# A change to a kernel

A Trainium2 kernel in Tile. Each change is traced through the code before it is run; then its result is given, and at the end why.

## The inputs

From the reference program:

~~~python
D_MODEL = 1024
BATCH = 1
SEQ = 256
DEPTH = 1
GRID_W = 64
CTX_LEN = 256
N_MIXERS = 3
MIX_SHORTCONV = 0
MIX_HYENA = 1
MIX_ATTN = 2
CONV_W = 3
EPS = 1e-6
HY_ORDER = 2
HY_EMB = 33
HY_BANDS = (HY_EMB - 1) // 2
HY_FILTER_HIDDEN = 64
HY_FAST_DECAY = 0.3
HY_SLOW_DECAY = 1.5
HY_TARGET = 1e-2
HEAD_DIM = 128
N_Q_HEADS = D_MODEL // HEAD_DIM
N_KV_HEADS = 2
Q_PER_KV = N_Q_HEADS // N_KV_HEADS
AXIS_DIM = HEAD_DIM // 2
ROPE_THETA = 10000.0
Q_BLOCK = 128
N_EXPERTS = 16
EC_CAPACITY_FACTOR = 2
D_EXPERT = D_MODEL
POOL_WIDTH = D_MODEL // 2
POOL_WINDOWS = (2, 4, 8, 16)
POOL_GROUPS = len(POOL_WINDOWS)
POOL_GROUP_DIM = POOL_WIDTH // POOL_GROUPS
HEAD_DIM_2 = 64
ATTN_WIDTH = D_MODEL - POOL_WIDTH
ATTN_HEADS = ATTN_WIDTH // HEAD_DIM_2
MIX_WIDTH = POOL_WIDTH + ATTN_WIDTH
MOBA_BLOCK = 256
MOBA_TOPK = 3
Q_CHUNK = 128
MEM_LEN = 256
XATTN_HEADS = 4
XATTN_HEAD_DIM = D_MODEL // XATTN_HEADS
D_FF = 2816
CONV_WIDTH = 3
_drawn_inputs = setup_inputs
def setup_inputs(seed=0):
    out = dict(first_inputs(seed))
    for name, value in second_inputs(seed + 1).items():
        if name != "x":
            out[name + "_2"] = value
    return out
def setup_inputs(seed=0):
    import zlib
    import numpy as np
    out = dict(_drawn_inputs(seed))
    spreads = {}
    factors = {'ada_b': 3.322,
     'norm_g': 3.599,
     'q_norm_g_2': 5.714,
     'k_norm_g_2': 5.043,
     'norm_xattn_g_2': 5.977,
     'norm_mem_g_2': 4.188,
     'xq_norm_g_2': 5.873,
     'xk_norm_g_2': 6.696,
     'conv_b_2': 64.0,
     'pool_scale_2': 8.0,
     'norm_ffn_g_2': 8.0}
    for name, (base, spread) in spreads.items():
        noise = np.random.default_rng([zlib.crc32(name.encode()), seed]).standard_normal(out[name].shape)
        drawn = base * np.exp(spread * noise) if base else spread * noise
        out[name] = jnp.asarray(drawn.astype(out[name].dtype))
    for name, factor in factors.items():
        out[name] = (out[name] * factor).astype(out[name].dtype)
    return out
~~~

## The kernel

This version passes the check below. Parts that the changes do not touch are left out, as marked.

~~~python
from contextlib import ExitStack
import concourse.bass as bass
import concourse.tile as tile
from concourse import mybir
from concourse._compat import with_exitstack
from concourse.bass import ds, ts
F32 = mybir.dt.float32
F32R = mybir.dt.float32r
BF16 = mybir.dt.bfloat16
AF = mybir.ActivationFunctionType
ALU = mybir.AluOpType
AX = mybir.AxisListType
PSUM = bass.MemoryType.PSUM
P = 128
S = 256
D = 1024
KT = D // P
NE = 16
CAP = 32
DFF = 2816
NF = DFF // P
EPS = 1e-6
POOL_WINDOWS = (2, 4, 8, 16)
VECS = [
# ... lines 25 to 38 left out
VOFF = {}
# ... lines 40 to 43 left out
NVEC = _n
COFF = {"ident": 0, "iota": 128, "cos": 160, "sin": 288, "inv": 416, "mask": 480}
NCONST = 608
class Pipe:
    def __init__(self, lag):
        self.lag = lag
        self.q = []
        self.due = []
    def add(self, prep, pe, post=None):
        got = prep() if prep else None
        self.q.append([pe, post, got])
        if len(self.q) > 1:
            self._ready(self.q[-2])
        while len(self.q) > self.lag:
            self._pop()
    def _ready(self, e):
        if e[2] is not None and e[2][-1] is not None:
            e[2][-1]()
            e[2] = (*e[2][:-1], None)
    def job(self, fn, *a):
        self.add(None, lambda: fn(*a))
    def later(self, n, fn, *a):
        self.due.append([n, fn, a])
    def _pop(self):
        self._ready(self.q[0])
        pe, post, got = self.q.pop(0)
        if got is None:
            pe()
        else:
            pe(*got[:-1])
        due, self.due = self.due, []
        for d in due:
            d[0] -= 1
        self.due = [d for d in due if d[0] > 0]
        if post:
            post()
        for d in due:
            if d[0] <= 0:
                d[1](*d[2])
    def flush(self):
        while self.q:
            self._pop()
        while self.due:
            due, self.due = self.due, []
            for d in due:
                d[1](*d[2])
@with_exitstack
def dit_blocks_kernel(
# ... lines 92 to 113 left out
    outT: bass.AP,
    dbg=None,
):
    nc = tc.nc
    mm = nc.tensor.matmul
    ctx.enter_context(tc.manual_schedule())
    cp = ctx.enter_context(tc.tile_pool(name="cp", bufs=1))
    wr = ctx.enter_context(tc.tile_pool(name="wr", bufs=5))
    sp = ctx.enter_context(tc.tile_pool(name="sp", bufs=3))
    pacc = ctx.enter_context(tc.tile_pool(name="pacc", bufs=4, space=PSUM))
    pb = ctx.enter_context(tc.tile_pool(name="pb", bufs=4, space=PSUM))
    sm = ctx.enter_context(tc.tile_pool(name="sm", bufs=2))
    pipe = Pipe(3)
    vec = cp.tile([P, NVEC], F32, name="vec")
    nc.scalar.dma_start(vec, vecs)
    resid = cp.tile([P, KT, S], F32, name="resid")
    nc.sync.dma_start(resid, xT)
    con = cp.tile([P, 480], F32, name="con")
    nc.scalar.dma_start(con, consts[:, 0:480])
    poolw = cp.tile([P, 4, P], F32, name="poolw")
    qkg = cp.tile([P, 4, 64], F32, name="qkg")
    def V(name, i=0, n=1):
        o = VOFF[name] + i
        return vec[:, o : o + n]
    def C(name, n, i=0):
        o = COFF[name] + i
        return con[:, o : o + n]
    gg = cp.tile([P, 2], F32, name="gg")
    nc.gpsimd.tensor_mul(gg, V("xq_norm_g_2", 0, 2), V("xk_norm_g_2", 0, 2))
    ident = C("ident", P)
    ones = cp.tile([P, 1], F32, name="ones")
    nc.gpsimd.memset(ones, 1.0)
    half = cp.tile([P, 16], F32, name="half")
    nc.gpsimd.memset(half, -0.5)
    identb = cp.tile([P, P], BF16, name="identb")
    nc.gpsimd.tensor_copy(identb, ident)
    maskb = cp.tile([P, P], BF16, name="maskb")
    def actA(n):
        return cp.tile([P, 2, KT, S], F32R, tag="actA", name=n)
    def actB(n):
        return cp.tile([P, 2, KT, S], F32R, tag="actB", name=n)
    def f(ap):
        return ap.bitcast(F32)
    uid = [0]
    def nm(s):
        uid[0] += 1
        return f"{s}_{uid[0]}"
    extra = []
    nload = [0]
    def load(src, pieces=1, cols=False):
        nload[0] += 1
        pool = extra[0] if extra and nload[0] % 6 == 0 else wr
        t = pool.tile([P, 4096], F32, tag=f"w_{pool.name}", name=nm("w"))
        t = t.rearrange("p (a b) -> p a b", b=src.shape[2])[:, 0 : src.shape[1]]
        n = src.shape[2 if cols else 1] // pieces
        for i in range(pieces):
            sl = (slice(None), slice(None), ts(i, n)) if cols else (slice(None), ts(i, n))
            nc.sync.dma_start(t[sl], src[sl])
        return t
    def load_cols(w, c0, pieces=1, cols=False):
        return load(w[:, c0 : c0 + 512].rearrange("(k p) n -> p k n", p=P), pieces, cols)
    def load_rows(w, r0, n=512, pieces=1):
        return load(w[r0 : r0 + n, :].rearrange("(k p) n -> p k n", p=P), pieces)
    def split_w(wap):
        a, b = wap.shape[1], wap.shape[2]
        hi = sp.tile([P, a, b], F32R, tag="whi", name=nm("whi"), bufs=4)
        lo = sp.tile([P, a, b], F32R, tag="wlo", name=nm("wlo"))
        nc.scalar.copy(hi, wap)
        return hi, lo, lambda: nc.vector.tensor_sub(lo, wap, f(hi))
    def bank(pool, n="b"):
        return pool.tile([P, 512], F32, tag=pool.name, name=nm(n))
    def products(ps, hi, lo, act, ks, k0, first, last, **kw):
        for part in (ks[:-1], ks[-1:]):
            for k in part:
                mm(ps, hi[:, k], act[:, 0, k0 + k], start=(first and k == ks[0]), stop=False, **kw)
                mm(ps, hi[:, k], act[:, 1, k0 + k], start=False, stop=False, **kw)
            for k in part:
                mm(ps, lo[:, k], act[:, 0, k0 + k], start=False, stop=(last and k == ks[-1]), **kw)
    def proj_chan(w, act, post, pool=None):
        pool = pool or pb
        box = []
        def pe(hi, lo):
            box.append(bank(pool)[:, 0:S])
            products(box[0], hi, lo, act, range(KT), 0, True, True)
        pipe.add(lambda: split_w(w), pe, lambda: post(box[0]))
    def proj_part(w, act, banks, ms, k0, post=None):
        n = w.shape[1]
        out = lambda m: banks[m % 4][:, ts(m // 4, S)]
        def pe(hi, lo):
            for i, m in enumerate(ms):
                products(
                    out(m), hi[:, :, ts(i, P)], lo[:, :, ts(i, P)], act, range(n), k0, k0 == 0 and m < 4, k0 + n == KT, skip_group_check=True
                )
        def fin():
            for m in ms:
                post(m, out(m))
        pipe.add(lambda: split_w(w), pe, fin if post else None)
    def proj_tok(w, act, post, pool=None):
        pool = pool or pb
        pss = []
        def piece(k2):
            def pe(hi, lo):
                if k2 == 0:
                    pss.extend(bank(pool) for _ in range(2))
                for i in range(2):
                    k = 2 * k2 + i
                    for t in range(2):
                        mm(pss[t], act[:, 0, k, ts(t, P)], hi[:, i], start=(k == 0), stop=False)
                        mm(pss[t], act[:, 1, k, ts(t, P)], hi[:, i], start=False, stop=False)
                for i in range(2):
                    k = 2 * k2 + i
                    for t in range(2):
                        mm(pss[t], act[:, 0, k, ts(t, P)], lo[:, i], start=False, stop=(k == KT - 1))
            def fin():
                if k2 == KT // 2 - 1:
                    for t in range(2):
                        post(t, pss[t])
            pipe.add(lambda: split_w(w[:, 2 * k2 : 2 * k2 + 2]), pe, fin)
        return [lambda k2=k2: piece(k2) for k2 in range(KT // 2)]
    def square(src):
        sq = sm.tile([P, S], F32, tag="sq", name=nm("sq"))
        nc.scalar.activation(sq, src, AF.Square)
        return sq
    def add_square(total, src, first):
        if first:
            nc.scalar.activation(total, src, AF.Square)
        else:
            nc.gpsimd.tensor_add(total, total, square(src))
    def sum_sq(ssp, sq, first=True, last=True):
        for t in range(2):
            mm(ssp[:, t : t + 1], sq[:, ts(t, P)], ones, start=(first and t == 0), stop=last, skip_group_check=True)
    def rstd_of(ss, scale, n):
        a = sm.tile([P, n], F32, tag=f"rs_a{n}", name=nm("rsa"))
        nc.vector.tensor_scalar(a, ss, scale, EPS, ALU.mult, ALU.add)
        r = sm.tile([P, n], F32, tag=f"rs_r{n}", name=nm("rsr"))
        nc.gpsimd.tensor_tensor(r, a, half[:, 0:n], ALU.pow)
        return r
    def bcast_cols(ps, r):
        for t in range(2):
            mm(ps[:, ts(t, P)], r[:, t : t + 1].to_broadcast([P, P]), ident, start=True, stop=True)
    def rstd_bcast(r):
        ps = bank(pb)
        bcast_cols(ps[:, 0:S], r)
        rb = sm.tile([P, S], F32, tag="rb", name=nm("rb"), bufs=1)
        nc.vector.tensor_copy(rb, ps[:, 0:S])
        return rb
    def split_act(act, k, src):
        nc.scalar.copy(act[:, 0, k], src)
        nc.vector.tensor_sub(act[:, 1, k], src, f(act[:, 0, k]))
    def split_scaled(act, k, src, col):
        nc.scalar.activation(act[:, 0, k], src, AF.Copy, scale=col)
        def low():
            nc.vector.scalar_tensor_tensor(act[:, 1, k], src, col, f(act[:, 0, k]), ALU.mult, ALU.subtract)
        return low
    mcol = cp.tile([P, 48], F32, name="mcol")
    siluc = cp.tile([P, 8], F32, name="siluc")
# ... lines 270 to 272 left out
    mo = moe.enter_context(tc.tile_pool(name="mo", bufs=1))
    with (
        tc.tile_pool(name="pa", bufs=1) as pa,
        tc.tile_pool(name="pa2", bufs=2) as pa2,
        tc.tile_pool(name="wx", bufs=1) as wx,
    ):
        extra.append(wx)
        def ada_load(g, q, pieces=1):
            return load(ada_w[256 * q : 256 * q + 256, 2048 * g : 2048 * g + 2048].rearrange("(k p) n -> p k n", p=P), pieces)
        ada_ps = {}
        rows = {}
        def ada_piece(g, q, w):
# ... lines 285 to 296 left out
            if q == 3:
                rows[g] = pa2.tile([P, 512], F32, tag="rows", name=nm("rows"), bufs=1)
                nc.vector.tensor_copy(rows[g], ada_ps[g])
        def ada_turn(g):
            tp = bank(pacc, "adat")
            for b in range(4):
                nc.tensor.transpose(tp[:, ts(b, P)], rows[g][:, ts(b, P)], ident)
            nc.vector.tensor_add(
                mcol[:, 16 * g : 16 * g + 16].rearrange("p (j b) -> p j b", b=4),
                tp.rearrange("p (b j r) -> p j b r", b=4, j=4)[:, :, :, 0],
                V("ada_b", 16 * g, 16).rearrange("p (j b) -> p j b", b=4),
            )
        w_ada = [ada_load(0, q, 1 + q // 3) for q in range(4)]
        w_c0 = load_cols(sc_w_in, 1024, pieces=4, cols=True)
        mask = pa.tile([P, P], F32, name="mask")
        rtr = pa.tile([P, KT, NE], F32, name="rtr")
        xn = f(actB("xn")[:, 0])
        tot = pa2.tile([P, S], F32, tag="tot", name="tot0")
        for k in range(KT):
            add_square(tot, resid[:, k], k == 0)
        ada_piece(0, 0, w_ada[0])
        ssp = bank(pb, "ss")
        sum_sq(ssp, tot)
        ada_piece(0, 1, w_ada[1])
# ... lines 321 to 326 left out
        gm = pa.tile([P, 8], F32, name="gm1")
        nc.vector.scalar_tensor_tensor(gm, mcol[:, SC1 : SC1 + 8], 1.0, V("norm_g", 0, 8), ALU.add, ALU.mult)
        h = actA("h")
        def norm1():
            tt = {}
            for k in range(KT + 2):
                if k < KT:
                    nc.scalar.activation(h[:, 0, k], xn[:, k], AF.Identity, scale=gm[:, k : k + 1], bias=mcol[:, SH1 + k : SH1 + k + 1])
                    tt[k] = pa2.tile([P, S], F32, tag="ht", name=nm("ht"), bufs=3)
                    nc.gpsimd.tensor_scalar(tt[k], xn[:, k], gm[:, k : k + 1], mcol[:, SH1 + k : SH1 + k + 1], ALU.mult, ALU.add)
                if k >= 2:
                    nc.vector.tensor_sub(h[:, 1, k - 2], tt[k - 2], f(h[:, 0, k - 2]))
# ... lines 339 to 341 left out
        def post_c(m, ps):
            cs[m] = pa2.tile([P, S], F32, tag="c", name=nm("c"), bufs=4)
            nc.scalar.copy(cs[m], ps)
        pads = [pa.tile([P, S + 2], F32, name=f"pad{i}") for i in range(2)]
# ... lines 346 to 348 left out
        def post_v(m, ps):
            p = pads[m % 2]
            nc.vector.tensor_mul(p[:, 1 : S + 1], cs[m], ps)
            y = pa2.tile([P, S], F32, tag="y", name=nm("y"), bufs=4)
            nc.vector.tensor_scalar_mul(y, p[:, 0:S], V("sc_conv", m))
            for j in range(1, 3):
                nc.vector.scalar_tensor_tensor(y, p[:, j : j + S], V("sc_conv", 8 * j + m), y, ALU.mult, ALU.add)
            ys[m] = y
        def post_b(m, ps):
            if not z:
                z.append(actB("z"))
            zt = pa2.tile([P, S], F32, tag="zt", name=nm("zt"))
            nc.vector.tensor_mul(zt, ys[m], ps)
            split_act(z[0], m, zt)
        gm2 = pa.tile([P, 8], F32, name="gm2")
        rg = pa.tile([P, KT, NE], F32, name="rg")
        lbias = pa.tile([P, NE], F32, name="lbias")
        tot = pa2.tile([P, S], F32, tag="tot", name="tot1")
        psums = {}
        def post_lat(m, ps):
            nc.vector.scalar_tensor_tensor(resid[:, m], ps, mcol[:, G1 + m : G1 + m + 1], resid[:, m], ALU.mult, ALU.add)
            if m < KT - 1:
                add_square(tot, resid[:, m], m == 0)
            else:
                psums["sq"] = square(resid[:, m])
        def lat_logits(m):
            if m == 0:
                psums["lg"] = bank(pacc, "lg")
            for t in range(2):
                mm(
                    psums["lg"][:, ts(t, NE)],
                    resid[:, m, ts(t, P)],
                    rg[:, m],
                    start=(m == 0 and t == 0),
                    stop=(m == KT - 1),
                    skip_group_check=True,
                )
        def router_gain():
            nc.vector.scalar_tensor_tensor(gm2, mcol[:, SC2 : SC2 + 8], 1.0, V("norm_g", 8, 8), ALU.add, ALU.mult)
            nc.vector.tensor_mul(rg, rtr, gm2.rearrange("p (k e) -> p k e", e=1).to_broadcast([P, KT, NE]))
            lb = bank(pacc, "lb")
            for k in range(KT):
                mm(lb[:, 0:NE], mcol[:, SH2 + k : SH2 + k + 1].to_broadcast([P, P]), rtr[:, k], start=(k == 0), stop=(k == KT - 1))
            nc.vector.tensor_copy(lbias, lb[:, 0:NE])
            nc.gpsimd.tensor_copy(maskb, mask)
        def lat_end():
            psums["ss"] = bank(pacc, "ss")
            sum_sq(psums["ss"], tot, True, False)
            sum_sq(psums["ss"], psums["sq"], False, True)
        n = 0
        for hf in range(2):
            for c0, post in ((1024, post_c), (2048, post_v), (0, post_b)):
                w = load_cols(sc_w_in, c0 + 512 * hf) if n else w_c0
                wa = ada_load((n - 1) // 4 + 1, (n - 1) % 4) if n else None
                for i in range(4):
                    m = 4 * hf + i
                    proj_chan(w[:, :, ts(i, P)], h, lambda ps, m=m, post=post: post(m, ps))
                    if n == 0 and i == 0:
                        norm1()
                        nc.scalar.dma_start(mask, consts[:, 480:608])
                        nc.scalar.dma_start(rtr, router.rearrange("(k p) e -> p k e", p=P))
                    if wa is not None and i == 2:
                        pipe.job(ada_piece, (n - 1) // 4 + 1, (n - 1) % 4, wa)
                        if n == 5:
                            pipe.job(ada_turn, 1)
                n += 1
        w_so = [load_cols(sc_w_out, 0)]
        wa = [ada_load(2, 1), ada_load(2, 2)]
        w_so.append(load_cols(sc_w_out, 512))
        wa.append(ada_load(2, 3))
        for m in range(KT):
            proj_chan(w_so[m // 4][:, :, ts(m % 4, P)], z[0], lambda ps, m=m: post_lat(m, ps))
            if m in (0, 2, 4):
                pipe.job(ada_piece, 2, 1 + m // 2, wa[m // 2])
            if m == 5:
                pipe.add(None, lambda: ada_turn(2), router_gain)
            if m == 6:
                for i in range(4):
                    pipe.job(lat_logits, i)
        for i in range(4, KT):
            pipe.job(lat_logits, i)
        pipe.job(lat_end)
        pipe.flush()
        extra.clear()
        if dbg: dbg("lat1", resid)
        rc = rstd_of(psums["ss"][:, 0:2], 1.0 / D, 2)
        logit = pa.tile([P, 2, NE], F32, name="logit")
        for t in range(2):
            nc.vector.scalar_tensor_tensor(logit[:, t], psums["lg"][:, ts(t, NE)], rc[:, t : t + 1], lbias, ALU.mult, ALU.add)
        rbp = bank(pb)
        bcast_cols(rbp[:, 0:S], rc)
        mx = pa.tile([P, 2], F32, name="mx")
        nc.vector.reduce_max(mx, logit, axis=AX.X)
        nmx = pa.tile([P, 2], F32, name="nmx")
        nc.vector.tensor_scalar_mul(nmx, mx, -1.0)
        rb = sm.tile([P, S], F32, tag="rb", name=nm("rb"), bufs=1)
        nc.vector.tensor_copy(rb, rbp[:, 0:S])
        ex = pa.tile([P, 2, NE], F32, name="ex")
        sums = pa.tile([P, 2], F32, name="sums")
        for t in range(2):
            nc.scalar.activation(ex[:, t], logit[:, t], AF.Exp, bias=nmx[:, t : t + 1], accum_out=sums[:, t : t + 1])
        rsum = pa.tile([P, 2], F32, name="rsum")
        nc.vector.reciprocal(rsum, sums)
        aff = mo.tile([P, 2, NE], F32, name="aff")
        for t in range(2):
            nc.vector.tensor_scalar_mul(aff[:, t], ex[:, t], rsum[:, t : t + 1])
        at_ps = bank(pb, "at")
        for t in range(2):
            nc.tensor.transpose(at_ps[0:NE, ts(t, P)], aff[:, t], ident)
        cur = pa2.tile([NE, S], F32, tag="cur", name="cur0")
# ... lines 459 to 461 left out
        for k in range(KT):
            t = pa2.tile([P, S], F32, tag="ht", name=nm("ht"), bufs=3)
            nc.gpsimd.tensor_mul(t, resid[:, k], rb)
            nc.scalar.activation(h2[:, k], t, AF.Identity, scale=gm2[:, k : k + 1], bias=mcol[:, SH2 + k : SH2 + k + 1])
        for q in range(2):
            for t in range(2):
                tp = bank(pb, "tp")
                for i in range(4):
                    nc.tensor.transpose(tp[:, ts(i, P)], h2[:, 4 * q + i, ts(t, P)], ident)
                nc.scalar.copy(h2t[:, t, ts(q, 512)], tp)
        for r in range(CAP // 8):
            m8 = pa.tile([NE, 8], F32, name=f"m8_{r}")
            nc.vector.max(m8, cur)
            nxt = pa2.tile([NE, S], F32, tag="cur", name=f"cur{r + 1}")
            nc.vector.match_replace(nxt, m8, cur, -1.0)
            cur = nxt
        sel = pa.tile([NE, S], F32, name="sel")
        nc.vector.tensor_scalar(sel, cur, 0.0, None, ALU.is_lt)
        cs_ = pa.tile([NE, S], F32, name="cs_")
        nc.vector.tensor_tensor_scan(cs_, sel, sel, 0.0, ALU.add, ALU.bypass)
        nc.vector.tensor_mul(cs_, cs_, sel)
        sl_ps = bank(pacc, "sl")
        for t in range(2):
            nc.tensor.transpose(sl_ps[:, ts(t, NE)], cs_[:, ts(t, P)], ident[0:NE, 0:NE])
        slot = pa.tile([P, 2, NE], F32, name="slot")
        nc.vector.tensor_copy(slot.rearrange("p t e -> p (t e)"), sl_ps[:, 0 : 2 * NE])
        if dbg: dbg("slot", slot); dbg("aff", aff)
        onehot = [mo.tile([P, 2, 4, CAP], F32, name=f"onehot{i}") for i in range(4)]
# ... lines 490 to 497 left out
    mx = moe.enter_context(tc.tile_pool(name="mx", bufs=1))
    xs = [mx.tile([P, KT, 4 * CAP], F32, name=f"xs{i}") for i in range(4)]
    def gather(q):
        for k4 in range(2):
            ps = bank(pb, "gx")
            for i in range(4):
                for t in range(2):
# ... lines 505 to 516 left out
    def mem_norm():
        w = load(memT)
        ssm = bank(pb, "ssm")
        for k in range(KT):
            sum_sq(ssm, square(w[:, k]), k == 0, k == KT - 1)
        mrb = rstd_bcast(rstd_of(ssm[:, 0:2], 1.0 / D, 2))
        m_act.append(actB("m_act"))
        for k in range(KT):
            nc.vector.scalar_tensor_tensor(w[:, k], w[:, k], V("norm_mem_g_2", k), mrb, ALU.mult, ALU.mult)
            split_act(m_act[0], k, w[:, k])
    def mem_keys(q):
        if q == 0:
            kvt[0] = cp.tile([P, 2, KT, S], F32, tag="actA", name="kvt")
        xkT = kvt[0][:, 0]
        w = load_cols(w_xkv, 512 * q)
        def post_xk(m, ps):
            nc.vector.tensor_scalar_mul(xkT[:, m], ps, gg[:, m % 2 : m % 2 + 1])
            sqk[m] = square(ps)
        def norm(head):
            ssk = bank(pb, "ssk")
            for i in range(2):
                sum_sq(ssk, sqk[2 * head + i], i == 0, i == 1)
            r = rstd_of(ssk[:, 0:2], 1.0 / 256, 2)
            bp = bank(pb, "bk")[:, 0:S]
            bcast_cols(bp, r)
            for i in range(2):
                nc.vector.tensor_mul(xkT[:, 2 * head + i], xkT[:, 2 * head + i], bp)
# ... lines 544 to 550 left out
    def mem_values(q):
        xv = kvt[0][:, 1].rearrange("p k s -> p (k s)").rearrange("p (t d) -> p t d", t=2)
        w = load_cols(w_xkv, 1024 + 512 * q)
        for j in proj_tok(w, m_act[0], lambda t, ps: nc.scalar.copy(xv[:, t, ts(q, 512)], ps)):
            j()
        pipe.flush()
    def gathers():
        for q in range(1, 4):
            gather(q)
# ... lines 560 to 565 left out
    with tc.tile_pool(name="pe", bufs=2) as pe:
        acc = [bank(pacc, "acc") for _ in range(4)]
        for e in range(NE):
            q4, e4 = e // 4, e % 4
            stp = bank(pb, "stp")
            rep = pe.tile([P, 2, P], F32, tag="rep", name=nm("rep"))
# ... lines 572 to 593 left out
            st = pe.tile([P, S], F32R, tag="st", name=nm("st"))
            nc.vector.tensor_copy(st, stp[:, 0:S])
            gcol = pe.tile([P, 1], F32, tag="gcol", name=nm("gcol"))
            nc.vector.tensor_copy(gcol, stp[:, S : S + 1])
            sil = pe.tile([P, 256], F32, tag="sil", name=nm("sil"))
            nc.scalar.activation(sil, gu[:, 0], AF.Silu)
            hid = pe.tile([P, 256], F32, tag="hid", name=nm("hid"))
# ... lines 601 to 604 left out
            hT = pe.tile([P, 256], F32, tag="hT", name=nm("hT"))
            nc.vector.tensor_copy(hT, tp[:, 0:256])
            yp = bank(pb, "yp")
            for hf in range(2):
                wt = load_rows(w_downe[e], 512 * hf, pieces=4 if e == NE - 1 and hf else 1)
                for i in range(4):
                    k = 4 * hf + i
                    for j in range(4):
                        mm(
                            yp[32 * j : 32 * j + 32, 0:256],
                            hT[:, (k % 2) * P + (k // 2) * CAP : (k % 2) * P + (k // 2) * CAP + CAP],
                            wt[:, i, ts(j, 256)],
                            start=(k == 0),
                            stop=(k == KT - 1),
                        )
            y = [pe.tile([P, 256], F32R, tag=f"y{i}", name=nm("y")) for i in range(2)]
            nc.scalar.activation(y[0], yp[:, 0:256], AF.Copy, scale=gcol)
            nc.vector.scalar_tensor_tensor(y[1], yp[:, 0:256], gcol, f(y[0]), ALU.mult, ALU.subtract)
            for j in range(4):
                for c2 in range(2):
                    for i in range(2):
                        mm(
                            acc[j][:, ts(c2, 256)],
                            y[i][32 * j : 32 * j + 32, ts(c2, P)],
                            st[32 * j : 32 * j + 32, :],
                            start=(e == 0 and c2 == 0 and i == 0),
                            stop=(e == NE - 1 and i == 1),
                            skip_group_check=True,
                        )
            if e in beside:
# ... lines 635 to 639 left out
    tp_ = tl.enter_context(tc.tile_pool(name="tp", bufs=1))
    def actC(n):
        return tp_.tile([P, 2, KT, S], F32R, tag="actC", name=n)
    rcb = {}
    totals = {}
    def finish_latent(key, act, gain):
        totals[key] = tp_.tile([P, S], F32, tag="tot", name=f"tot_{key}")
        low = []
        def post(m, ps):
            if key == "mix":
                nc.vector.scalar_tensor_tensor(resid[:, m], ps, mcol[:, G2 + m : G2 + m + 1], resid[:, m], ALU.mult, ALU.add)
            else:
                nc.vector.tensor_add(resid[:, m], ps, resid[:, m])
            low.append(split_scaled(act, m, resid[:, m], V(gain, m)))
            if m:
                low.pop(0)()
            add_square(totals[key], resid[:, m], m == 0)
            if m == KT - 1:
                low.pop(0)()
        return post
    def latent_rstd(key):
        ssp = bank(pb, "ss")
        sum_sq(ssp, totals[key])
        rcb[key] = rstd_of(ssp[:, 0:2], 1.0 / D, 2)
    with tc.tile_pool(name="mi", bufs=1) as px, tc.tile_pool(name="mi2", bufs=2) as px2:
        cosg = px.tile([P, 2, 2, 64], F32, name="cosg")
        sing = px.tile([P, 2, 2, 64], F32, name="sing")
# ... lines 667 to 669 left out
        qT = px.tile([P, 4, S], F32, name="qT")
        kT = px.tile([P, 4, S], F32, name="kT")
        vt = px.tile([P, 2, 512], F32, name="vt")
        wk = load_cols(w_in, 1024, pieces=4)
        wq, wv, wu = (load_cols(w_in, c) for c in (512, 1536, 0))
        def hd(ap):
            return ap.rearrange("p (h d) -> p h d", d=64)
        def big(n):
            return px2.tile([P, 512], F32, tag="big", name=nm(n), bufs=5)
        xg = actB("xg")
        post_moe = finish_latent("mix", xg, "norm_mix_g_2")
        def lat2(m):
            post_moe(m, acc[m // 2][:, ts(m % 2, 256)])
        def rstd_mix_b():
            rcb["b"] = rstd_bcast(rcb["mix"])
        turned = {}
        def post_qk(which, t, ps):
# ... lines 687 to 690 left out
            ss = px2.tile([P, 8], F32, tag="ss8", name=nm("ss8"))
            cb = cosg[:, t, which].rearrange("p (h d) -> p h d", h=1)
            sb = sing[:, t, which].rearrange("p (h d) -> p h d", h=1)
            box = []
            def norm():
                nc.vector.reduce_sum(ss, hd(t1), axis=AX.X)
                box.append(rstd_of(ss, 1.0 / 64, 8))
            def rope():
                nc.vector.tensor_mul(hd(raw), hd(raw), box[0].rearrange("p (h d) -> p h d", d=1).to_broadcast([P, 8, 64]))
                t2 = big("t2")
                nc.gpsimd.tensor_mul(hd(t2)[:, :, 0:32], hd(raw)[:, :, 32:64], sb[:, :, 0:32].to_broadcast([P, 8, 32]))
                nc.gpsimd.tensor_mul(hd(t2)[:, :, 32:64], hd(raw)[:, :, 0:32], sb[:, :, 32:64].to_broadcast([P, 8, 32]))
                nc.vector.tensor_mul(hd(t1), hd(raw), cb.to_broadcast([P, 8, 64]))
                box.append(t2)
            def fin():
                nc.vector.tensor_add(t1, t1, box[1])
                turned[which, t] = t1
            pipe.later(1, norm)
            pipe.later(2, rope)
            pipe.later(3, fin)
        def turn_qk(which, t):
            tp = bank(pb, "qkT")
            for i in range(4):
                nc.tensor.transpose(tp[:, ts(i, P)], turned[which, t][:, ts(i, P)], ident)
            nc.scalar.copy((kT if which else qT)[:, :, ts(t, P)], tp.rearrange("p (i n) -> p i n", i=4))
        kj = proj_tok(wk, xg, lambda t, ps: pipe.later(1, post_qk, 1, t, ps))
        qj = proj_tok(wq, xg, lambda t, ps: post_qk(0, t, ps), pool=pacc)
        vj = proj_tok(wv, xg, lambda t, ps: nc.scalar.activation(vt[:, t], ps, AF.Copy, scale=rcb["mix"][:, t : t + 1]), pool=pacc)
        pooled = {}
        def post_u(g, ps):
            win = POOL_WINDOWS[g]
            u = px2.tile([P, 16 + S], F32, tag="u", name=nm("u"), bufs=4)
# ... lines 723 to 726 left out
            while step < win:
                n = px2.tile([P, 16 + S], F32, tag="win", name=nm("win"))
# ... lines 729 to 732 left out
            nc.gpsimd.tensor_mul(s[:, 16:32], s[:, 16:32], C("inv", 16, 16 * g))
            nc.gpsimd.tensor_scalar(s[:, 32:], s[:, 32:], 1.0 / win, None, ALU.mult)
            nc.gpsimd.tensor_sub(u[:, 16:], s[:, 16:], u[:, 16:])
            pooled[g] = u[:, 16:]
        cat = actC("cat")
        def pool_mix(g):
            ps = bank(pb, "pool")[:, 0:S]
            mm(ps, poolw[:, g], pooled[g], start=True, stop=True)
            pipe.later(1, split_scaled(cat, g, ps, V("pool_scale_2", g)))
        st_ = {}
        def scores(hp):
            sps = [bank(pacc, "s") for _ in range(2)]
            for t in range(2):
                for i in range(2):
                    o = sps[i][:, P * t : P * t + P * (t + 1)]
                    mm(o, qT[ts(i, 64), hp, ts(t, P)], kT[ts(i, 64), hp, 0 : P * (t + 1)], start=True, stop=False, skip_group_check=True)
                for i in range(2):
                    mm(sps[i][:, 2 * P * t : 2 * P * t + P], identb, maskb, start=False, stop=True, skip_group_check=True)
            mxs = px2.tile([P, 4], F32, tag="mxs", name=nm("mxs"))
            for i in range(2):
# ... lines 753 to 756 left out
            sums = px2.tile([P, 4], F32, tag="sums", name=nm("sums"))
# ... lines 758 to 763 left out
        def diag(hp):
            pr, sums = st_[hp]
            nc.vector.reciprocal(sums, sums)
            dg = px2.tile([P, 4, P], F32, tag="dg", name=nm("dg"), bufs=1)
            for c in range(4):
                nc.vector.tensor_scalar_mul(dg[:, c], ident, sums[:, c : c + 1])
            st_[hp] = pr, dg
        def turn_p(hp):
            pr, dg = st_[hp]
            st_[hp] = []
            for i in range(2):
                tp = bank(pb, "pT")
                for b in range(3):
                    mm(tp[:, ts(b, P)], pr[i][:, ts(b, P)], dg[:, 2 * i + (b > 0)], start=True, stop=True)
                pT = big("pT")
                if i:
                    nc.scalar.copy(pT[:, 0 : 3 * P], tp[:, 0 : 3 * P])
                else:
                    nc.vector.tensor_copy(pT[:, 0 : 3 * P], tp[:, 0 : 3 * P])
                st_[hp].append(pT)
        def weigh(hp):
            o_ps = bank(pb, "o")
            for i in range(2):
                h0 = 128 * hp + 64 * i
                mm(o_ps[ts(i, 64), 0:S], vt[:, 0, h0 : h0 + 64], st_[hp][i][:, 0:S], start=True, stop=False, skip_group_check=True)
            for i in range(2):
                h0 = 128 * hp + 64 * i
                mm(o_ps[ts(i, 64), P:S], vt[:, 1, h0 : h0 + 64], st_[hp][i][:, S : S + P], start=False, stop=True, skip_group_check=True)
            split_act(cat, 4 + hp, o_ps[:, 0:S])
        def uj(g):
            proj_chan(wu[:, :, ts(g, P)], xg, lambda ps: post_u(g, ps))
        job = pipe.job
        for k2 in range(4):
            kj[k2]()
            lat2(2 * k2)
            lat2(2 * k2 + 1)
        job(latent_rstd, "mix")
        if dbg: dbg("lat2", resid)
        qj[0]()
# ... lines 803 to 830 left out
        job(weigh, 1)
        xg2 = actB("xg2")
        post_wo = finish_latent("x", xg2, "norm_xattn_g_2")
        w_o = [load_cols(w_out, 512 * q) for q in range(2)]
        wo_acc = [bank(pacc, "woa") for _ in range(4)]
        def wo(m, k0):
            proj_part(w_o[m // 4][:, k0 : k0 + 4, ts(m % 4, P)], cat, wo_acc, [m], k0, post_wo if k0 else None)
        job(pool_mix, 1)
        job(turn_p, 2)
# ... lines 840 to 855 left out
    with tc.tile_pool(name="cx", bufs=1) as px, tc.tile_pool(name="cx2", bufs=2) as px2:
        for m in range(3, KT):
            wo(m, 4)
        if dbg: pipe.flush(); dbg("lat3", resid)
        rc2 = px.tile([P, 2], F32, name="rc2")
        xqT = px.tile([P, KT, S], F32, name="xqT")
        scq = px.tile([P, 4, 2], F32, name="scq")
        def rstd_x():
            latent_rstd("x")
            nc.vector.tensor_mul(rc2, rcb["x"], rcb["x"])
        def post_xq(m, ps):
            nc.vector.tensor_copy(xqT[:, m], ps)
            if m % 2 == 0:
                sqk[m // 2] = px2.tile([P, S], F32, tag="sqk", name=nm("sqk"))
            add_square(sqk[m // 2], ps, m % 2 == 0)
        def xq_sums(head):
            ssq = bank(pb, "ssq")
            sum_sq(ssq, sqk[head])
            t = px2.tile([P, 2], F32, tag="t2", name=nm("t2"))
            nc.vector.tensor_mul(t, ssq[:, 0:2], rc2)
            r = rstd_of(t, 1.0 / 256, 2)
            pipe.later(1, lambda: nc.vector.scalar_tensor_tensor(scq[:, head], r, 1.0 / 16, rcb["x"], ALU.mult, ALU.mult))
        def xscores(head):
            sps = bank(pb, "xs").rearrange("p (t n) -> p t n", t=2)
            for t in range(2):
                for i in range(2):
                    mm(sps[:, t], xqT[:, 2 * head + i, ts(t, P)], xkT[:, 2 * head + i], start=(i == 0), stop=(i == 1))
            mxs = px2.tile([P, 2], F32, tag="mxs", name=nm("mxs"))
            nc.vector.reduce_max(mxs, sps, axis=AX.X)
            nc.vector.scalar_tensor_tensor(mxs, mxs, -1.0, scq[:, head], ALU.mult, ALU.mult)
            pr = px2.tile([P, 2, S], F32, tag="pr", name=nm("pr"))
            sums = px2.tile([P, 2], F32, tag="sums", name=nm("sums"))
            for t in range(2):
                c = slice(t, t + 1)
                nc.scalar.activation(pr[:, t], sps[:, t], AF.Exp, bias=mxs[:, c], scale=scq[:, head, c], accum_out=sums[:, c])
            def norm():
                nc.vector.reciprocal(sums, sums)
                dg = px2.tile([P, 2, P], F32, tag="dg", name=nm("dg"))
                for t in range(2):
                    nc.vector.tensor_scalar_mul(dg[:, t], ident, sums[:, t : t + 1])
                st_[head] = pr, dg
            pipe.later(1, norm)
        def xturn(head):
            pr, dg = st_[head]
            tp = bank(pb, "xpT")
            for b in range(2):
                for t in range(2):
                    mm(tp[:, b * S + t * P : b * S + t * P + P], pr[:, t, ts(b, P)], dg[:, t], start=True, stop=True)
            pT = px2.tile([P, 2, S], F32, tag="pT", name=nm("pT"))
            nc.scalar.copy(pT.rearrange("p b s -> p (b s)"), tp)
            st_[head] = pT
        def xweigh(head):
            for i in range(2):
                o_ps = bank(pb, "xo")[:, 0:S]
                for b in range(2):
                    mm(o_ps, xv[:, b, 256 * head + P * i : 256 * head + P * i + P], st_[head][:, b], start=(b == 0), stop=(b == 1))
                split_act(oact, 2 * head + i, o_ps)
        oact = actC("oact")
        w_q = [load_cols(w_xq, 512 * q) for q in range(2)]
        def xq(m):
            proj_chan(w_q[m // 4][:, :, ts(m % 4, P)], xg2, lambda ps: post_xq(m, ps))
        xq(0)
        xq(1)
        job(rstd_x)
        xq(2)
        job(xq_sums, 0)
        xq(3)
        job(xscores, 0)
        xq(4)
        job(xq_sums, 1)
        xq(5)
        job(xturn, 0)
        job(xscores, 1)
        xq(6)
        job(xq_sums, 2)
        job(xweigh, 0)
        xq(7)
        job(xturn, 1)
        job(xscores, 2)
        w_o2 = [load_cols(w_xo, 512 * q) for q in range(2)]
        xo_acc = [bank(pacc, "xoa") for _ in range(4)]
        xg3 = actB("xg3")
        post_xo = finish_latent("f", xg3, "norm_ffn_g_2")
        def xo(m):
            proj_part(w_o2[m // 4][:, 0:4, ts(m % 4, P)], oact, xo_acc, [m], 0)
        def xo4(q, k0):
            proj_part(w_o2[q][:, k0 : k0 + 2], oact, xo_acc, range(4 * q, 4 * q + 4), k0, post_xo if k0 == 6 else None)
        job(xweigh, 1)
        job(xq_sums, 3)
        xo(0)
        xo(1)
        job(xscores, 3)
        job(xturn, 2)
        xo(2)
        xo(3)
        xo(4)
        job(xweigh, 2)
        job(xturn, 3)
        xo(5)
        xo(6)
        xo(7)
        job(xweigh, 3)
        xo4(0, 4)
        xo4(1, 4)
        xo4(0, 6)
    with tc.tile_pool(name="fp", bufs=2) as fp:
        xo4(1, 6)
        if dbg: pipe.flush(); dbg("lat4", resid)
        acc = None
        cvs = {}
        hds = {}
        def rstd_f_b():
            rcb["fb"] = rstd_bcast(rcb["f"])
        def post_up(fi, a, ps):
            if a == 0:
                cvs[fi] = fp.tile([P, 2, S], F32, tag="cv", name=nm("cv"), bufs=3)
            cv = cvs[fi]
            ch = a * NF + fi
            u = fp.tile([P, S], F32, tag="u", name=nm("u"), bufs=3)
            nc.vector.tensor_mul(u, ps, rcb["fb"])
            nc.scalar.activation(cv[:, a], u, AF.Identity, scale=V("conv_w_2", 88 + ch), bias=V("conv_b_2", ch))
            def taps():
                nc.vector.scalar_tensor_tensor(cv[:, a, 1:S], u[:, 0 : S - 1], V("conv_w_2", 44 + ch), cv[:, a, 1:S], ALU.mult, ALU.add)
                nc.vector.scalar_tensor_tensor(cv[:, a, 2:S], u[:, 0 : S - 2], V("conv_w_2", ch), cv[:, a, 2:S], ALU.mult, ALU.add)
                if a == 0:
                    nc.scalar.activation(cv[:, 0], cv[:, 0], AF.Silu)
                else:
                    nc.vector.tensor_mul(cv[:, 0], cv[:, 0], cv[:, 1])
                    hds[fi] = fp.tile([P, 2, 1, S], F32R, tag="hd", name=nm("hd"), bufs=4)
                    split_act(hds[fi], 0, cv[:, 0])
            pipe.later(1, taps)
        def down_pe(fi, hi, lo):
            h_ = hds[fi]
            for m in range(8):
                o = acc[m // 2][:, ts(m % 2, 256)]
                mm(o, hi[:, m], h_[:, 0, 0], start=(fi == 0 and m % 2 == 0), stop=False, skip_group_check=True)
                mm(o, hi[:, m], h_[:, 1, 0], start=False, stop=False, skip_group_check=True)
                mm(o, lo[:, m], h_[:, 0, 0], start=False, stop=(fi == NF - 1), skip_group_check=True)
        wds = {}
        def down(fi):
            if fi % 4 == 0:
                wds[fi // 4] = load_rows(w_down, P * fi, min(512, DFF - P * fi))
            pipe.add(
                lambda: split_w(wds[fi // 4][:, fi % 4].rearrange("p (m n) -> p m n", m=8)),
                lambda hi, lo: down_pe(fi, hi, lo),
            )
        for fi in range(NF):
            if fi % 2 == 0:
                t = wr.tile([P, 4096], F32, tag="w_wr", name=nm("w"))
                wt = t.rearrange("p (k n) -> p k n", k=KT)
                for a in range(2):
                    nc.sync.dma_start(
                        wt[:, :, ts(a, 256)],
                        w_up[:, a * DFF + P * fi : a * DFF + P * fi + 256].rearrange("(k p) n -> p k n", p=P),
                    )
            for a in range(2):
                c0 = a * 256 + (fi % 2) * P
                def post(ps, fi=fi, a=a):
                    if fi:
                        post_up(fi, a, ps)
                    else:
                        pipe.later(3 - 2 * a, post_up, fi, a, ps)
                proj_chan(wt[:, :, c0 : c0 + P], xg3, post)
                if fi == 0:
                    job((latent_rstd, rstd_f_b)[a], *(("f",) if a == 0 else ()))
            if fi == 1:
                acc = [bank(pacc, "facc") for _ in range(4)]
            if fi >= 2:
                down(fi - 2)
        down(NF - 2)
        down(NF - 1)
        pipe.flush()
        for m in range(KT):
            o = fp.tile([P, S], F32, tag="o", name=nm("o"), bufs=8)
            nc.vector.tensor_add(o, acc[m // 2][:, ts(m % 2, 256)], resid[:, m])
            (nc.sync if m % 2 else nc.scalar).dma_start(outT[ts(m, P), :], o)
def _constants():
    import numpy as np
    con = np.zeros((P, NCONST), np.float32)
    con[:, 0:128] = np.eye(P, dtype=np.float32)
    q, k = np.arange(P)[:, None], np.arange(P)[None, :]
    con[:, 480:608] = np.where(k <= q, 0.0, -1e30)
    con[:, 128:160] = np.arange(1, CAP + 1, dtype=np.float32)
    inv = np.float32(10000.0) ** (-np.arange(32, dtype=np.float32) / np.float32(32))
    ang = np.arange(S, dtype=np.float32)[:, None] * inv[None, :]
    cos, sin = np.cos(ang), np.sin(ang)
    for t in range(2):
        sl = slice(P * t, P * t + P)
        con[:, 160 + 64 * t : 224 + 64 * t] = np.concatenate([cos[sl], cos[sl]], 1)
        con[:, 288 + 64 * t : 352 + 64 * t] = np.concatenate([-sin[sl], sin[sl]], 1)
    for g, w in enumerate(POOL_WINDOWS):
        con[:, 416 + 16 * g : 432 + 16 * g] = 1.0 / np.minimum(np.arange(16) + 1, w)
    return con
def _prepare(inputs):
    import numpy as np
    a = {k: np.asarray(v) for k, v in inputs.items()}
    cols = lambda v: np.ascontiguousarray(v).reshape(-1, P).T
    tr = lambda x: np.ascontiguousarray(x[0].T.reshape(KT, P, S).transpose(1, 0, 2))
    qg, kg = a["q_norm_g_2"][0], a["k_norm_g_2"][0]
    swap = lambda g: np.concatenate([g[32:], g[:32]])
    return {
        "xT": tr(a["x"]),
        "memT": tr(a["mem_2"]),
        "vecs": np.ascontiguousarray(np.concatenate([cols(a[n]) for n, _ in VECS], axis=1)),
        "consts": _constants(),
        "qk_g": np.stack([qg, kg, swap(qg), swap(kg)])[None],
        "ada_w": a["ada_w"][0],
        "sc_w_in": a["sc_w_in"][0],
# ... lines 1064 to 1077 left out
def kernel(**inputs):
# ... lines 1079 to 1081 left out
    arrays = _prepare(inputs)
    nc = bacc.Bacc("TRN2", target_bir_lowering=False, num_devices=1)
    args = [
        nc.dram_tensor(f"in_{n}", v.shape, mybir.dt.from_np(v.dtype), kind="ExternalInput").ap() for n, v in arrays.items()
    ]
    out = nc.dram_tensor("outT", (D, S), F32, kind="ExternalOutput").ap()
    with tile.TileContext(nc) as tc:
        dit_blocks_kernel(tc, *args, out)
    r = run_bass_kernel_spmd(nc, [{f"in_{n}": v for n, v in arrays.items()}], core_ids=[0])
    return np.ascontiguousarray(r.results[0]["outT"].T)[None]
~~~

## The check

Each version is built for the chip and then run in the instruction-level simulator with its race detector on. The run must end, and the outputs must be finite and agree with the reference within bounds. A version can fail by a data race, a semaphore race, a deadlock, NaN or inf, wrong values, a read of memory that it has not written, or a refusal by the build. The simulator fills memory that was never written with NaN and refuses most reads of bytes that still belong to an earlier tile. Tile gives a tile its slot at its first write; tiles of one tag take their slots in the order in which the code first writes them, while other ready work may be reordered; a deadlock over slots is found when the kernel is built. The race detector takes semaphore waits and drains, with what follows from them, as order. Queue order serves between TensorE's matmuls and transposes, except in the row-tile case below; on another engine it does not order a compute instruction's write after an earlier compute instruction's read, whatever the distance. It also counts as data races, when nothing orders them, two engines on one PSUM bank and 32-partition quadrant, reads included; two matmuls from different row tiles of one tiling mode into one bank and quadrant; and two Pool instructions in which different Q7 cores both read or both write the same 16 partitions, the cores being counted from each operand's start partition. A wait on an engine's compute instruction covers its earlier compute instructions. Most reads of SBUF or PSUM bytes last written under another tensor's name are refused, padding included.

## Change 1, to the kernel above

~~~diff
--- before.py
+++ after.py
@@ -182,20 +182,31 @@
         return hi, lo, lambda: nc.vector.tensor_sub(lo, wap, f(hi))
     def bank(pool, n="b"):
         return pool.tile([P, 512], F32, tag=pool.name, name=nm(n))
-    def products(ps, hi, lo, act, ks, k0, first, last, **kw):
-        for part in (ks[:-1], ks[-1:]):
+    def products(ps, hi, lo, act, ks, k0, first, last, parts=(0, 1), **kw):
+        for i in parts:
+            part = (ks[:-1], ks[-1:])[i]
             for k in part:
                 mm(ps, hi[:, k], act[:, 0, k0 + k], start=(first and k == ks[0]), stop=False, **kw)
                 mm(ps, hi[:, k], act[:, 1, k0 + k], start=False, stop=False, **kw)
             for k in part:
                 mm(ps, lo[:, k], act[:, 0, k0 + k], start=False, stop=(last and k == ks[-1]), **kw)
-    def proj_chan(w, act, post, pool=None):
-        pool = pool or pb
-        box = []
+    held = []
+    def proj_chan(w, act, post, hold=False):
         def pe(hi, lo):
-            box.append(bank(pool)[:, 0:S])
-            products(box[0], hi, lo, act, range(KT), 0, True, True)
-        pipe.add(lambda: split_w(w), pe, lambda: post(box[0]))
+            ps = bank(pb)[:, 0:S]
+            args = ps, hi, lo, act, range(KT), 0, True, True
+            products(*args, parts=(0,))
+            held.append((args, post))
+        def fin():
+            while not hold and held:
+                held.pop(0)()
+        def pe_all(hi, lo):
+            pe(hi, lo)
+            if not hold:
+                for i, (args, p) in enumerate(held):
+                    products(*args, parts=(1,))
+                    held[i] = lambda p=p, ps=args[0]: p(ps)
+        pipe.add(lambda: split_w(w), pe_all, fin)
     def proj_part(w, act, banks, ms, k0, post=None):
         n = w.shape[1]
         out = lambda m: banks[m % 4][:, ts(m // 4, S)]
@@ -913,7 +924,7 @@
         oact = actC("oact")
         w_q = [load_cols(w_xq, 512 * q) for q in range(2)]
         def xq(m):
-            proj_chan(w_q[m // 4][:, :, ts(m % 4, P)], xg2, lambda ps: post_xq(m, ps))
+            proj_chan(w_q[m // 4][:, :, ts(m % 4, P)], xg2, lambda ps: post_xq(m, ps), hold=m == 0)
         xq(0)
         xq(1)
         job(rstd_x)
@@ -940,18 +951,18 @@
             proj_part(w_o2[m // 4][:, 0:4, ts(m % 4, P)], oact, xo_acc, [m], 0)
         def xo4(q, k0):
             proj_part(w_o2[q][:, k0 : k0 + 2], oact, xo_acc, range(4 * q, 4 * q + 4), k0, post_xo if k0 == 6 else None)
+        xo(0)
         job(xweigh, 1)
         job(xq_sums, 3)
-        xo(0)
         xo(1)
+        xo(2)
         job(xscores, 3)
         job(xturn, 2)
-        xo(2)
         xo(3)
         xo(4)
         job(xweigh, 2)
+        xo(5)
         job(xturn, 3)
-        xo(5)
         xo(6)
         xo(7)
         job(xweigh, 3)
@@ -971,7 +982,7 @@
                 cvs[fi] = fp.tile([P, 2, S], F32, tag="cv", name=nm("cv"), bufs=3)
             cv = cvs[fi]
             ch = a * NF + fi
-            u = fp.tile([P, S], F32, tag="u", name=nm("u"), bufs=3)
+            u = fp.tile([P, S], F32, tag="u", name=nm("u"), bufs=4)
             nc.vector.tensor_mul(u, ps, rcb["fb"])
             nc.scalar.activation(cv[:, a], u, AF.Identity, scale=V("conv_w_2", 88 + ch), bias=V("conv_b_2", ch))
             def taps():
@@ -1011,19 +1022,22 @@
             for a in range(2):
                 c0 = a * 256 + (fi % 2) * P
                 def post(ps, fi=fi, a=a):
-                    if fi:
+                    n = {(0, 0): 3, (0, 1): 3, (1, 0): 1}.get((fi, a))
+                    if n:
+                        pipe.later(n, post_up, fi, a, ps)
+                    else:
                         post_up(fi, a, ps)
-                    else:
-                        pipe.later(3 - 2 * a, post_up, fi, a, ps)
-                proj_chan(wt[:, :, c0 : c0 + P], xg3, post)
-                if fi == 0:
-                    job((latent_rstd, rstd_f_b)[a], *(("f",) if a == 0 else ()))
+                proj_chan(wt[:, :, c0 : c0 + P], xg3, post, hold=fi == 0 and a == 0)
+                if fi == 0 and a:
+                    job(latent_rstd, "f")
+                if fi == 1 and a == 0:
+                    job(rstd_f_b)
             if fi == 1:
                 acc = [bank(pacc, "facc") for _ in range(4)]
-            if fi >= 2:
-                down(fi - 2)
-        down(NF - 2)
-        down(NF - 1)
+            if fi >= 3:
+                down(fi - 3)
+        for fi in range(NF - 3, NF):
+            down(fi)
         pipe.flush()
         for m in range(KT):
             o = fp.tile([P, S], F32, tag="o", name=nm("o"), bufs=8)
~~~

### Trace

1. The hunks in order.
- `products` gains `parts`, an index tuple into `(ks[:-1], ks[-1:])`. It touches the PSUM matmul order.
- `proj_chan` loses `pool`, and gains `hold` and the shared list `held`. It touches `pb` banks and the `whi`/`wlo` tiles, which are read later.
- `xq` passes `hold=m == 0`.
- The `xo` order moves: `xo(0)` goes before `job(xweigh, 1)`, `xo(2)` before `job(xscores, 3)`, `xo(5)` before `job(xturn, 3)`. It touches `oact` (tag `actC`) and `xo_acc`.
- Tag `u` goes from 3 to 4 slots.
- FFN: `post_up` delays become 3, 3, 1 for (0,0), (0,1), (1,0). `hold` is set for (0,0), the jobs `latent_rstd` and `rstd_f_b` move, and `down` lags by 3. It touches `pb`, `u`, `cv`, `hd` and `w_wr`.

2. `products`. With the default `parts=(0, 1)`, `i` gives `ks[:-1]` and then `ks[-1:]`, the old order. For `ks = range(8)` part 0 is k = 0..6 with `start` at k = 0, and part 1 is k = 7 with `stop`. Splitting the two leaves the flags unchanged. `proj_part` passes no `parts`, so it computes as before.

3. `held`. Can a callable be unpacked as a tuple? On a plain trip `pe` appends one tuple, the loop replaces it by a lambda, and `fin` pops it, so `held` is empty again. On a held trip the tuple stays. The next `proj_chan` pop appends a second tuple, runs part 1 of both, and posts both in order. `xq(0)`/`xq(1)` and (0,0)/(0,1) are adjacent, so nothing else sees the list half full. The lambda binds `p` and `ps` as defaults.

The two open accumulations lie in different `pb` banks. The Trainium skill's PSUM page says that `first_mm` clears only the bank holding the output, so the second start does not clear the first group's bits.

4. Weight slots under `hold`. `whi` has 4 slots and `wlo` has 3, from `sp`. Pipe order is xq0, xq1, rstd_x, xq2, xq_sums0.
- Adding xq2 writes its hi and pops xq0 (part 0).
- Adding xq_sums0 runs `_ready` on xq2, writing its lo, and pops xq1, which ends xq0.

Live lo tiles are xq0, xq1, xq2: three. Live hi tiles are the same three. In the FFN the order (0,0), (0,1), latent_rstd, (1,0), rstd_f_b gives the same count. The job placed after the pair keeps it within the slots.

5. FFN delays. `_pop` decrements `due` before it calls `post`, so a fresh entry first counts at the next pop. The pop of (0,1) posts (0,0) and (0,1) with n = 3. Then latent_rstd leaves 2, (1,0) leaves 1 and itself adds n = 1, and rstd_f_b brings all three to 0. They run after `rstd_f_b` has set `rcb["fb"]`, in the order (0,0), (0,1), (1,0). `cvs[0]` therefore exists before its a = 1 use.

6. `pb` banks in that stretch are (0,0), (0,1), ss, (1,0), and then the broadcast bank, a fifth on 4 slots. Is there a cycle? The banks of (0,0), (0,1) and (1,0) wait for `fb`, which needs the broadcast bank. The ss bank is last read by `nc.vector.tensor_scalar(a, ss, ...)` in `rstd_of`, inside the earlier job and independent of `fb`. Slots come from a free pool, so the broadcast takes ss's slot once that read is done. No cycle is seen.

7. Tag `u`. At the rstd_f_b pop three `u` tiles are written and three `taps` queued for the next pop. That pop is (1,1): its `post` writes a fourth `u` before the taps run. Four slots hold four. In the steady state a tap follows one pop later, so fewer are live.

8. `down` lag. For a middle f, pops run P(f,0), P(f,1), D(f-3). The taps of (f,1) run at the end of the D(f-3) pop and write `hds[f]`, after `hds[f-3]` was read. Four `hd` slots cover f-3..f. For the first, `hds[0]` is written at the (1,1) pop, before D(0), which is added at fi = 3. At the end, `range(19, 22)` adds downs 19, 20, 21, so all 22 run. `wds[k]` is loaded at fi = 4k+3 and last split at fi = 4k+6, before `wds[k+1]`.

9. `xo` reordering. `xo(m)` is `proj_part(w_o2[m // 4][:, 0:4, ts(m % 4, P)], oact, xo_acc, [m], 0)`. `n = w.shape[1]` is 4 and `k0` is 0, so `products` reads `act[:, 0, k]` and `act[:, 1, k]` for k = 0, 1, 2, 3.

Who writes those? `xweigh(head)` calls `split_act(oact, 2 * head + i, o_ps)`: head 0 writes k = 0, 1 and head 1 writes k = 2, 3. Nothing else printed writes `oact`.

10. Pipe order now ends `xq(7)`, `xturn 1`, `xscores 2`, `xo(0)`, `xweigh 1`, `xq_sums 3`, `xo(1)`. The queue is FIFO (`self.q.pop(0)`), and each entry runs its `pe` at its own pop. Could the lag rescue the order? `xweigh 1` is added after `xo(0)` and so pops after it, and neither uses `later` for these matmuls or for `split_act`. Part `ks[:-1]` of `xo(0)` reads k = 2 and part `ks[-1:]` reads k = 3, both traced before their writer.

Tile builds a read-after-write edge only from earlier writes, so the later `split_act` becomes a write after that read and cannot precede it.

11. What lies in those bytes? `oact = actC("oact")` takes the single `actC` slot of `tp_` (bufs=1), which `cat` held before. Its first writes, by `xweigh(0)`, cover k = 0, 1 only. Bytes of k = 2, 3 were last written as `cat` (`split_scaled(cat, g, ...)` with g = 2, 3). The read is of another tile's bytes, which the simulator refuses; it stops there before wrong numbers can reach the output.

12. The other moves. `xo(1)` and `xo(2)` pop after `xweigh 1`, so k = 0..3 are complete. `xo(5)` needs only heads 0 and 1, so passing `xturn 3` does no harm. The `xo4` calls from k0 = 4 stay after `xweigh 3`. `xo(0)` alone is too early.

13. Weighing. The hold mechanism, slots, banks and FFN delays close in steps 2 to 8. The read in steps 9 to 11 is certain on every schedule, since the program order itself puts reader before writer. The forecast is a refused read of `oact` channels 2 and 3 in `xo(0)`, still holding `cat`'s bytes.

Verdict before the run: it reads memory that it has not written, or goes out of bounds (chance of passing: 3 in 100).

### Result

The version read memory that it had not written, or went out of bounds.

~~~text
RuntimeError: Attempt to read data for sbuf tensor oact_5620 (id: 660) accessed memory that's potentially conflicting with
  - cat_4628 (line 653, id: 508)
~~~

## Trying a fix

Steps 9 to 11 found it: `oact_5620` (id 660) is read while bytes of `cat_4628` (line 653, id 508) remain; the moved `xo(0)` is at fault. The repair must put it behind `job(xweigh, 1)`; its old place after `job(xq_sums, 3)` also gives `split_act` an intervening job.

~~~diff
--- before.py
+++ after.py
@@ -952,7 +952,7 @@
         def xo4(q, k0):
             proj_part(w_o2[q][:, k0 : k0 + 2], oact, xo_acc, range(4 * q, 4 * q + 4), k0, post_xo if k0 == 6 else None)
-        xo(0)
         job(xweigh, 1)
         job(xq_sums, 3)
+        xo(0)
         xo(1)
         xo(2)
~~~

`xweigh(1)` now pops before `xo(0)`, so all four k that `xo(0)` reads are written first. Three projections now stand in a row; at lag 3 they need at most four `whi` and three `wlo` tiles, which exist. The failed version got through the build, which speaks against a slot deadlock over the five `pb` banks. The FFN stretch has not yet run: a race or wrong order there could still show. Chance of passing: 89 in 100.

The patched version passed the check.

The run confirms that the printed fault is cured under the simulator; the patched version was not run on a chip. It adds no order beyond what was there before the change, and gives up only the early `xo(0)`: `xo(2)` and `xo(5)` keep their moved places. The hold, the FFN delays and the `down` lag passed together, so none is proven alone.

## Why change 1 failed

The rule comes from the check: most reads of SBUF or PSUM bytes last written under another tensor's name are refused, this matmul's read of `oact` among them. Before the change, `job(xweigh, 1)` stood ahead of `xo(0)`, and `Pipe` pops first in, first out.

A chip would be harmed too (not run): the code makes `xo(0)` multiply stale `cat` values into `xo_acc`, giving wrong finite numbers.

The trace in hindsight. The forecast was right, and steps 9 to 11 decided it; the message names the same pair of tensors. The failing run got through the build, so no slot deadlock stood in the way, but it did not settle the run-time checks of steps 2 to 8. The patched version keeps those lines and passes, which settles them for the simulator as a whole. Step 6's slot argument rested partly on how Tile frees slots. The trace named no second fault, and none showed.

To carry over. When jobs in a software pipeline are reordered, list the exact channels each consumer slices and check that every writer of them is queued earlier, above all where a one-slot tag still holds an older tile.
